# A change to a kernel

A Trainium2 kernel in Tile. Each change is traced through the code before it is run; then its result is given, and at the end why.

## The inputs

From the reference program:

~~~python
D_MODEL = 1024
BATCH = 1
SEQ = 512
DEPTH = 2
N_A_LAYERS = DEPTH // 2
N_B_LAYERS = DEPTH - N_A_LAYERS
D_FF = 2816
RWKV_HEAD = 64
RWKV_HEADS = D_MODEL // RWKV_HEAD
LORA_DECAY = 64
LORA_AAA = 64
LORA_GATE = 160
RWKV_LN_EPS = 64e-5
N_SHIFT_MIX = 6
DIFF_HEAD = 64
DIFF_HEADS = D_MODEL // (2 * DIFF_HEAD)
DIFF_V_HEAD = 2 * DIFF_HEAD
Q_BLOCK = 128
NORM_EPS = 1e-6
SUBLN_EPS = 1e-5
DEPTH_2 = 1
GRID_W = 64
CTX_LEN = 256
MLA_HEADS = 8
MLA_NOPE = 64
MLA_ROPE = 32
MLA_V = 64
Q_LORA = 256
KV_LORA = 128
MLA_WIDTH = MLA_HEADS * MLA_V
NA_HEADS = 8
NA_DIM = 64
NA_KR = 8
NA_KC = 16
NA_WIDTH = NA_HEADS * NA_DIM
ROPE_THETA = 10000.0
EPS = 1e-6
KV_SPLITS = (KV_LORA, MLA_ROPE, NA_WIDTH, NA_WIDTH)
Q_SPLITS = (Q_LORA, MLA_WIDTH, NA_WIDTH, NA_WIDTH, D_MODEL, D_MODEL)
KV_COLS = KV_LORA + MLA_ROPE + 2 * NA_WIDTH
IN_WIDTH = KV_COLS + Q_LORA + MLA_WIDTH + 2 * NA_WIDTH + 2 * D_MODEL
_drawn_inputs = setup_inputs
def setup_inputs(seed=0):
    out = dict(first_inputs(seed))
    for name, value in second_inputs(seed + 1).items():
        if name != "x":
            out[name + "_2"] = value
    return out
def setup_inputs(seed=0):
    import zlib
    import numpy as np
    out = dict(_drawn_inputs(seed))
    spreads = {}
    factors = {'ffn_norm': 3.217,
     'mix_norm': 4.511,
     'rwkv_w1': 8.0,
     'rwkv_w2': 8.0,
     'rwkv_a0': 4.823,
     'rwkv_k_k': 64.0,
     'rwkv_k_a': 8.0,
     'rwkv_ln_g': 53.89,
     'rwkv_ln_b': 50.595,
     'kv_norm': 6.767,
     'k_norm': 8.0,
     'diff_q_norm': 8.0,
     'diff_subln': 64.0,
     'ctx_2': 7.004,
     'c_ctx_2': 2.956,
     'b_mod_2': 8.0,
     'norm_g_2': 8.0,
     'g_cq_2': 8.0,
     'w_uq_2': 6.849,
     'g_ckv_2': 8.0,
     'rpb_2': 64.0}
    for name, (base, spread) in spreads.items():
        noise = np.random.default_rng([zlib.crc32(name.encode()), seed]).standard_normal(out[name].shape)
        drawn = base * np.exp(spread * noise) if base else spread * noise
        out[name] = __import__('jax').numpy.asarray(drawn.astype(out[name].dtype))
    for name, factor in factors.items():
        out[name] = (out[name] * factor).astype(out[name].dtype)
    return out
~~~

## The kernel

This version passes the check below. Parts that the changes do not touch are left out, as marked.

~~~python
import math
from contextlib import ExitStack, contextmanager
import numpy as np
import concourse.bass as bass
import concourse.tile as tile
from concourse import mybir
F32 = mybir.dt.float32
F32R = mybir.dt.float32r
I32 = mybir.dt.int32
AF = mybir.ActivationFunctionType
ALU = mybir.AluOpType
AX = mybir.AxisListType
PSUM = bass.MemoryType.PSUM
DRAM = bass.MemoryType.DRAM
P = 128
T = 512
C = 1024
NK = 8
DFF = 2816
# ... lines 20 to 25 stand in the diff
    "ffn_norm00", "ffn_norm01", "ffn_norm10", "ffn_norm11", "mix0", "mix1",
    "mu0", "mu1", "mu2", "mu3", "mu4", "mu5",
    "a0", "k_k", "k_a", "r_k", "ln_g", "ln_b", "kv_norm",
    "norm_g2", "final_g", "c2", "cc2", "bm0", "bm1", "bm2",
# ... lines 30 to 32 left out
def fm(v):
    return np.ascontiguousarray(np.asarray(v).reshape(-1, P).T)
# ... lines 35 to 41 left out
def pack(inp):
    a = {k: np.asarray(v) for k, v in inp.items()}
    o = {}
    o["xT"] = np.ascontiguousarray(a["x"][0].T.reshape(NK, P, T).transpose(1, 0, 2))
# ... lines 46 to 96 left out
    o["ctxT"] = np.ascontiguousarray(a["ctx_2"][0].T.reshape(NK, P, 256).transpose(1, 0, 2))
# ... lines 98 to 106 left out
def pack_rhs(w):
    k, m = w.shape
    return np.ascontiguousarray(w.reshape(k // P, P, m // T, T).transpose(2, 1, 0, 3).reshape(m // T, P, -1))
def rpb_layout(rpb):
# ... lines 111 to 115 left out
    for b in range(4):
        q = 16 * b + qc[:, None]
        k = KC0[b] + kc[None, :]
        cs = np.clip(q - 8, 0, 48)
# ... lines 120 to 159 left out
class K:
    def __init__(self, tc, es, I):
        self.tc, self.nc, self.I = tc, tc.nc, I
        self.es = es
        pool = lambda name, bufs, **kw: es.enter_context(tc.tile_pool(name=name, bufs=bufs, **kw))
        self.cp = pool("cp", 1)
        self.xp = pool("xp", 8)
        self.hp = pool("hp", 16)
        self.wp = pool("wp", 3)
# ... lines 169 to 174 left out
        for k in range(NK):
            t = self.xp.tile([P, T], F32, tag="x", name=f"x{k}")
            nc.sync.dma_start(t, I["xT"][:, k, :])
            self.x.append(t)
        self.vec = self.cp.tile([P, NV], F32, name="vec")
        nc.scalar.dma_start(self.vec, I["vec"])
        self.cst = self.cp.tile([P, I["cst"].shape[1]], F32, name="cst")
# ... lines 182 to 185 left out
        self.vec2 = self.cp.tile([P, 6], F32, name="vec2")
        nc.scalar.dma_start(self.vec2, I["vec2"])
    @contextmanager
    def phase(self, name, banks=None):
        self.banks = banks or {"A": 2, "B": 3, "C": 3}
        with self.tc.tile_pool(name=name, bufs=1, reuse_waits="tile") as u:
            with self.tc.tile_pool(name=name + "ps", bufs=1, space=PSUM, reuse_waits="tile") as self.ps:
# ... lines 193 to 196 left out
    def unit(self, tag, bufs, dt=F32, w=T):
        self.n += 1
        return self.u.tile([P, w], dt, tag=tag, name=f"{tag}{self.n}", bufs=bufs)
    def hunit(self, dt=F32):
        self.n += 1
        return self.hp.tile([P, T], dt, tag="h", name=f"hl{self.n}")
    def bank(self, tag, name="ps"):
        self.n += 1
        return self.ps.tile([P, T], F32, tag=tag, name=f"{name}{self.n}", bufs=self.banks[tag])
    def stage(self, dt=F32, tag="gn", w=T):
        self.n += 1
        return self.st.tile([P, w], dt, tag=tag, name=f"{tag}{self.n}",
                            bufs={"gn": 3, "h": 2, "sq": 2, "sqa": 1, "R": 1}[tag])
    def small(self, w, tag, bufs=2, dt=F32):
        self.n += 1
        return self.sm.tile([P, w], dt, tag=tag, name=f"{tag}{self.n}", bufs=bufs)
    def tiny(self, w, tag, bufs=2, dt=F32):
        self.n += 1
        return self.u.tile([P, w], dt, tag=tag, name=f"{tag}{self.n}", bufs=bufs)
    def wraw(self, src, n):
        self.n += 1
        raw = self.wp.tile([P, 1024], F32, tag="raw", name=f"raw{self.n}", bufs=3)
        self.nc.sync.dma_start(raw[:, :n * P], src)
        return raw
    def wload(self, src, n, own=False):
        nc = self.nc
        w = n * P
        raw = self.wraw(src, n)
        pool, bufs, tag = (self.u, 1, "own") if own else (self.wp, 3, "w")
        hi = pool.tile([P, 1024], F32R, tag=tag + "hi", name=f"whi{self.n}", bufs=bufs)
        lo = pool.tile([P, 1024], F32R, tag=tag + "lo", name=f"wlo{self.n}", bufs=bufs)
# ... lines 228 to 231 left out
        mm = self.nc.tensor.matmul
        mm(out, wh, xh, start=start, stop=False)
        mm(out, wh, xl, start=False, stop=False)
        mm(out, wl, xh, start=False, stop=stop)
# ... lines 236 to 238 left out
    def proj_steps(self, out, src, hl):
        nk = len(hl)
        for c0 in range(0, nk, 8):
            n = min(8, nk - c0)
            hi, lo = self.wload(src[:, c0 * P:(c0 + n) * P], n)
            for j in range(n):
# ... lines 245 to 252 stand in the diff
            nc.scalar.copy(hi, src)
            nc.vector.tensor_tensor(lo, src, hi.bitcast(F32), op=ALU.subtract)
        else:
# ... lines 256 to 258 left out
    def rsqrt(self, x, w, eps, mul, tag="rq", op=None):
        nc = self.nc
        fam = "rq" if tag == "rtok" else tag
        sm = self.small if tag == "rtok" else self.tiny
        a, y, t = (sm(w, f"{fam}_{n}", bufs=1) for n in "ayt")
        z = self.small(w, tag) if tag == "rtok" else self.tiny(w, tag, bufs=1 if tag == "kn_r" else 2)
        if op is None:
            nc.vector.tensor_scalar(a, x, mul, eps, op0=ALU.mult, op1=ALU.add)
        else:
            nc.vector.tensor_scalar(a, x, eps, None, op0=op)
        s = sm(w, f"{fam}_s", bufs=1, dt=I32)
        nc.vector.tensor_scalar(s, a.bitcast(I32), 1, None, op0=ALU.logical_shift_right)
        nc.vector.tensor_scalar(y.bitcast(I32), s, -1, 0x5f3759df, op0=ALU.mult, op1=ALU.add)
        for i in range(3):
            nc.vector.tensor_tensor(t, y, y, op=ALU.mult)
            nc.vector.scalar_tensor_tensor(t, t, -0.5, a, op0=ALU.mult, op1=ALU.mult)
            nc.vector.scalar_tensor_tensor(z if i == 2 else y, t, 1.5, y, op0=ALU.add, op1=ALU.mult)
        return z
    def rstd_tok(self, acc, n, eps):
        nc = self.nc
        ps = self.bank("A", "ssp")
        for b in range(4):
            nc.tensor.matmul(ps[:, b:b + 1], acc[:, b * P:(b + 1) * P], self.ones[:, 0:1], start=True, stop=True)
        return self.rsqrt(ps[:, 0:4], 4, eps, 1.0 / n, tag="rtok")
    def bcast(self, r, nb, bank="A"):
        nc = self.nc
        pr = self.bank(bank, "rbp")
        d = self.stage(tag="sq")
        d3 = d[:, 0:nb * P].rearrange("p (b t) -> p b t", b=nb)
        nc.vector.tensor_tensor(d3, self.ident.rearrange("p (o t) -> p o t", o=1).broadcast_to([P, nb, P]),
                                r.rearrange("p (b o) -> p b o", o=1).broadcast_to([P, nb, P]), op=ALU.mult)
        for b in range(nb):
            nc.tensor.matmul(pr[:, b * P:(b + 1) * P], self.ones, d[:, b * P:(b + 1) * P], start=True, stop=True)
        R = self.stage(tag="R")
        nc.scalar.copy(R[:, 0:nb * P], pr[:, 0:nb * P])
        return R
    def rstd_bc(self, r):
        return self.bcast(r, 4)
    def ffn(self, pre, l, s, nxt, perm=False):
# ... lines 298 to 300 left out
        with self.phase("ffn") as self.u:
            R = pre.R()
            hh = []
            mod = self.modulation() if (l, s) == (0, 0) else iter(())
            for j in range(NF):
                pg, pu = self.bank("B", "pg"), self.bank("C", "pu")
                self.proj(pg, self.I[f"wi{l}{s}"][j, 0], hl)
                self.proj(pu, self.I[f"wi{l}{s}"][j, 1], hl)
                gn = self.stage()
                nc.vector.tensor_tensor(gn, pg, R, op=ALU.mult)
                nc.scalar.activation(gn, gn, AF.Silu)
                nc.gpsimd.tensor_tensor(gn, gn, R, op=ALU.mult)
                h = self.stage(tag="h")
                nc.vector.tensor_tensor(h, pu, gn, op=ALU.mult)
                next(mod, None)
                hh.append(self.split(h, self.unit("hh", 44, F32R), self.unit("hh", 44, F32R)))
            for _ in mod:
                pass
            for c in range(NK):
                po = self.bank("BC"[c % 2], "po")
                self.proj(po, self.I[f"wo{l}{s}"][c], hh)
                if perm:
                    t = self.stage(tag="h")
# ... lines 324 to 329 left out
    def tok_proj(self, src, hl, tags, use):
        mm = self.nc.tensor.matmul
        ws = [self.wload(src[:, c * 1024:(c + 1) * 1024], 8, c == 3) for c in range(4)]
        for i in range(len(tags)):
            o = self.bank(tags[i], "ptk")
            for k in range(NK):
                xh, xl = hl[k](i)
                s = slice((k % 2) * T, (k % 2) * T + T)
# ... lines 338 to 342 left out
    def head_norm_tok(self, src, hl, rtok, gain, out, tag, ttag="C"):
        nc = self.nc
        ts = []
        ss = self.tiny(32, "hn_ss")
        def use(i, o):
            t = self.unit("hn", 4)
            nc.scalar.activation(t, o, AF.Copy, scale=rtok[:, i:i + 1])
            sq = self.stage(tag="sq")
            nc.gpsimd.tensor_tensor(sq, t, t, op=ALU.mult)
            nc.vector.tensor_reduce(ss[:, i * 8:i * 8 + 8], sq.rearrange("p (h d) -> p h d", h=8), axis=AX.X, op=ALU.add)
            ts.append(t)
        self.tok_proj(src, hl, [tag] * 4, use)
        r = self.rsqrt(ss, 32, NORM_EPS, 1.0 / 64, tag="hn_r")
        for i, t in enumerate(ts):
            t3 = t.rearrange("p (h d) -> p h d", h=8)
            rb = r[:, i * 8:i * 8 + 8].rearrange("p (h o) -> p h o", o=1).broadcast_to([P, 8, 64])
            nc.vector.tensor_tensor(t3, t3, rb, op=ALU.mult)
        for m in range(4):
            pt = self.bank(ttag, "ptr")
            for i in range(4):
                nc.tensor.transpose(pt[:, i * P:(i + 1) * P], ts[i][:, m * P:(m + 1) * P], self.ident)
# ... lines 364 to 366 left out
    def shared_kv(self, pre, nxt):
        nc, I = self.nc, self.I
        self.kd = self.dr.tile([NK, P, T], F32, name="kd")
        self.vd = self.dr.tile([P, 4, C], F32, name="vd")
        hl = self.tok_slices(pre.hl)
        with self.phase("kv") as self.u:
            rtok = pre.rtok()
            pre.R()
            for q in range(2):
                def out(m, pt):
                    k = self.unit("kn", 3)
                    nc.scalar.activation(k, pt, AF.Copy, scale=self.vec2[:, 0:1])
                    nc.sync.dma_start(self.kd[4 * q + m], k)
                self.head_norm_tok(I["w_kvk"][q], hl, rtok, None, out, "B")
            for q in range(2):
                def use(i, o):
                    v = self.unit("vn", 3)
                    nc.scalar.activation(v, o, AF.Copy, scale=rtok[:, i:i + 1])
                    nc.sync.dma_start(self.vd[:, i, q * T:(q + 1) * T], v)
# ... lines 386 to 388 left out
    def mix(self, h, i, k):
        nc = self.nc
        t = self.stage()
        nc.scalar.activation(t, h[k], AF.Copy, scale=self.omu[:, i * 8 + k:i * 8 + k + 1])
        nc.vector.scalar_tensor_tensor(t[:, 1:], h[k][:, :T - 1], self.v(f"mu{i}", k), t[:, 1:], op0=ALU.mult, op1=ALU.add)
        return t
    def time_mix(self, pre, nxt):
        nc, I = self.nc, self.I
        mm = nc.tensor.matmul
        ck = lambda t: t.rearrange("p (c t) -> p c t", t=64)
        mb = lambda mask, n: mask.rearrange("p (o t) -> p o t", o=1).broadcast_to([P, n, 64])
        HR = [slice(0, 64), slice(64, 128)]
        dram = lambda n, s: self.dr.tile(s, F32, name=n)
        xs, bvd, bond = dram("xs", [P, NK, T]), dram("bvd", [NK, P, T]), dram("bond", [NK, P, T])
# ... lines 403 to 405 left out
        XP, XKV, XY, XRB, XBH, XAT, XRT, XW = range(8)
# ... lines 407 to 410 left out
        with self.phase("tm", {"A": 4, "B": 1, "C": 1, "D": 2}) as self.u:
            f = lambda name: self.unit("f", 16)
            tr = lambda: self.unit("tr", 6)
            lw = lambda src, p=P: self.load(self.unit("lw", 3), src, p)
            hun = self.hunit
            R = pre.R()
            c0 = VCOL["mu0"]
            self.omu = self.tiny(48, "omu", bufs=1)
            nc.vector.tensor_scalar(self.omu, self.vec[:, c0:c0 + 48], -1.0, 1.0, op0=ALU.mult, op1=ALU.add)
            oka = self.tiny(8, "oka", bufs=1)
# ... lines 421 to 423 left out
            for m in range(NK):
                h.append(hun())
                nc.vector.scalar_tensor_tensor(h[m], self.x[m], self.v("mix0", m), R, op0=ALU.mult, op1=ALU.mult)
# ... lines 427 to 431 left out
            th, ta = self.unit("th", 2), self.unit("th", 2)
# ... lines 433 to 435 left out
            G = [dict() for _ in range(2)]
            def xunit():
                self.n += 1
                return self.xp.tile([P, T], F32, tag="x", name=f"xu{self.n}")
            def yn():
                self.n += 1
                return self.u.tile([P, 4, T], F32, tag="YN", name=f"YN{self.n}", bufs=1)
            def pre1(g):
                D = G[g]
                gs = slice(g * T, (g + 1) * T)
                w2, a2 = lw(I["w2a"][:, gs], 65), lw(I["a2"][:, gs], 64)
                sig = yn()
                sig = [sig[:, b, :] for b in range(4)]
# ... lines 449 to 454 left out
                for m in range(4):
                    pm = self.bank("A", "pm")
                    mm(pm, a2[0:64, m * P:(m + 1) * P], ta[0:64, :], start=True, stop=True)
                    D["A"].append(hun())
                    nc.scalar.activation(D["A"][m], pm, AF.Sigmoid, bias=self.v("a0", 4 * g + m))
                    yield 860
                D["E"], D["Ei"], D["fs"], D["e0"] = [], [], self.tiny(32, "fs"), self.tiny(32, "e0", bufs=1)
                fs, e0 = ck8(D["fs"]), ck8(D["e0"])
                for m in range(4):
# ... lines 464 to 466 left out
                    e, ei = xunit(), xunit()
# ... lines 468 to 477 left out
            def kout(g, i, src):
                pk = [self.bank("A", "pk") for _ in range(4)]
                G[g]["p%d" % i] = pk
                for c in range(4):
                    wh, wl = self.wload(src[g][:, c * 1024:(c + 1) * 1024], 8)
                    for j in range(2):
                        k = 2 * c + j
                        hi, lo = self.split(self.mix(h, i, k), self.unit("mx", 4, F32R), self.unit("mx", 4, F32R))
# ... lines 486 to 493 stand in the diff
                kk, km = [], []
                for m in range(4):
                    v, pk = 4 * g + m, D["p1"][m]
                    sq = self.stage(tag="sq")
                    nc.scalar.activation(sq, pk, AF.Square, scale=self.v("k_k", v))
                    t = self.stage(tag="h")
                    nc.scalar.activation(t, D["A"][m], AF.Identity, scale=self.v("k_a", v), bias=oka[:, v:v + 1])
                    kk.append(f("kk"))
# ... lines 502 to 524 stand in the diff
                    nc.gpsimd.tensor_tensor(t, D["A"][m], Ei, op=ALU.mult)
                    bt = f("bt")
                    nc.vector.scalar_tensor_tensor(bt, kk[m], -1.0, t, op0=ALU.mult, op1=ALU.mult)
                    a3, e3 = ck(kk[m]), ck(E)
                    nc.vector.tensor_tensor(a3[:, :, 1:64], a3[:, :, 1:64], e3[:, :, 0:63], op=ALU.mult)
                    nc.vector.tensor_tensor(a3[:, :, 0], a3[:, :, 0], ck8(D["e0"])[:, m, :], op=ALU.mult)
                    kt = f("kt")
                    nc.gpsimd.tensor_tensor(kt, km[m], Ei, op=ALU.mult)
                    D["bt"].append(bt)
                    D["kt"].append(kt)
                    self.spill(Xd[g], XAT, m, kk[m])
                    pab = small16(lambda o, c, hd: mm(o, bt[HR[hd], c], kk[m][HR[hd], c], start=True, stop=True))
                    U = self.unit("U", 4)
                    nc.vector.tensor_tensor(ck(U), ck(pab), mb(self.mS, 8), op=ALU.mult)
                    D["U"].append(U)
                    for b in range(2):
                        for hd in range(2):
                            q = 64 * hd + 32 * b
                            nc.sync.dma_start(ABd[g][b, m, hd].rearrange("c s t -> s c t"), ck(U)[q:q + 32, :, 32 * b:32 * b + 32])
                    yield 2200
            def small16(fn):
                p = self.bank("D", "pg")
                for c in range(8):
                    for hd in range(2):
                        fn(p[HR[hd], c * 64:c * 64 + 64], slice(c * 64, c * 64 + 64), hd)
# ... lines 550 to 554 left out
            ident2 = [self.ident[HR[i], HR[i]] for i in range(2)]
# ... lines 556 to 564 left out
            def subst(g):
                self.n += 1
                AL = self.wp.tile([P, 1024], F32, tag="raw", name=f"AL{g}", bufs=3)
                nc.sync.dma_start(AL, ABd[g].rearrange("b m h c s t -> (b m h c) (s t)"))
                A3 = AL.rearrange("p (s t) -> p s t", s=32)
                nc.vector.memset(AL[:, 0:1024:33], 1.0)
                for t in range(1, 32):
                    for i0 in range(0, t, 16):
                        n = min(16, t - i0)
                        w = t - i0
                        tmp = self.stage(tag="h")
                        tv = tmp[:, 0:n * w].rearrange("p (i s) -> p i s", i=n)
                        col = A3[:, i0:t, t].rearrange("p (o s) -> p o s", o=1).broadcast_to([P, n, w])
                        nc.vector.tensor_tensor(tv, A3[:, i0:i0 + n, i0:t], col, op=ALU.mult)
                        nc.vector.tensor_reduce(A3[:, i0:i0 + n, t], tv, axis=AX.X, op=ALU.add)
                    if t % 8 == 7:
                        yield 4000
                nc.sync.dma_start(WLd[g].rearrange("b m h c s t -> (b m h c) (s t)"), AL)
            def rdone(g):
                D = G[g]
                D["rt"] = []
                for m in range(4):
                    v, pr = 4 * g + m, D["p0"][m]
                    rt = f("rt")
                    nc.vector.tensor_tensor(rt, pr, D["E"][m], op=ALU.mult)
                    rk = self.stage(tag="sq")
                    nc.vector.scalar_tensor_tensor(rk, pr, self.v("r_k", v), D["km"][m], op0=ALU.mult, op1=ALU.mult)
                    D["rt"].append(rt)
                    self.spill(Xd[g], XRT, m, rt)
                    pb = self.bank("D", "pb")
                    mm(pb, self.bones, rk, start=True, stop=True)
                    bon = tr()
                    nc.scalar.copy(bon, pb)
                    nc.sync.dma_start(bond[v], bon)
                    yield 860
            def prepb(g):
                D = G[g]
                for m in range(4):
                    self.spill(Xd[g], XBH, m, tokens(D["bt"][m], ident2, tr()))
                    yield 1350
                    self.spill(Xd[g], XRB, m, masked(D["bt"][m], D["rt"][m], self.mI, tr()))
                    yield 1350
            def merge(g):
                D = G[g]
                for m in range(4):
                    U = D["U"][m]
                    for b in range(2):
                        for hd in range(2):
                            q = 64 * hd + 32 * b
                            nc.sync.dma_start(ck(U)[q:q + 32, :, 32 * b:32 * b + 32], WLd[g][b, m, hd].rearrange("c s t -> s c t"))
                    WT = self.stage(tag="h")
                    nc.vector.transpose(WT, U)
                    py = self.bank("D", "pyt")
                    for c in range(8):
                        for hd in range(2):
                            q = 64 * hd
                            mm(py[q + 32:q + 64, c * 32:c * 32 + 32], U[q:q + 32, c * 64 + 32:c * 64 + 64], WT[q:q + 32, c * 64:c * 64 + 32], start=True, stop=True)
                    YT = self.stage(tag="sq")
                    for hd in range(2):
                        q = 64 * hd
                        nc.scalar.copy(YT[q + 32:q + 64, 0:256], py[q + 32:q + 64, 0:256])
                    yield 900
                    pw_ = self.bank("D", "pw12")
                    for c in range(8):
                        for hd in range(2):
                            q = 64 * hd
                            mm(pw_[q:q + 32, c * 32:c * 32 + 32], YT[q + 32:q + 64, c * 32:c * 32 + 32], U[q + 32:q + 64, c * 64 + 32:c * 64 + 64], start=True, stop=True)
                    for hd in range(2):
                        q = 64 * hd
                        nc.vector.tensor_copy(ck(U)[q:q + 32, :, 32:64], pw_[q:q + 32, 0:256].rearrange("p (c t) -> p c t", t=32))
                    self.spill(Xd[g], XW, m, U)
                    yield 900
            def vdone(g):
                G[g]["vt"] = []
                for m in range(4):
                    vt = f("vt")
                    nc.scalar.copy(vt, G[g]["p2"][m])
                    G[g]["vt"].append(vt)
                yield 0
            def prepc(g, ms):
                D = G[g]
                for m in ms:
                    vt = D["vt"][m]
                    bv = tr()
                    self.load(bv, bond[4 * g + m])
                    nc.gpsimd.tensor_tensor(bv, bv, vt, op=ALU.mult)
                    nc.sync.dma_start(bvd[4 * g + m], bv)
                    V = tokens(vt, cent2, tr())
                    yield 1350
                    at, kt, rt = D["at"][m], D["kt"][m], D["rt"][m]
                    pr_ = lambda l, r: (lambda o, c, hd: mm(o, l[HR[hd], c], r[HR[hd], c], start=True, stop=True))
                    t = masked(kt, at, self.mS, tr())
                    yield 1350
                    self.spill(Xd[g], XP, m, prod(t, V, tr()))
                    yield 1350
                    t = tokens(kt, ident2, tr())
                    yield 1350
                    self.spill(Xd[g], XKV, m, prod(t, V, tr()))
                    yield 1350
                    t = masked(kt, rt, self.mI, tr())
# ... lines 665 to 694 stand in the diff
                    nc.sync.dma_start(ld, Xd[g][c])
                    x_ = lambda i: ld[:, i]
                    hp = lambda t, m, hd: t[HR[hd], m, :]
# ... lines 698 to 701 left out
                    if S is None:
                        U3 = x_(XP)
                    else:
                        pu = self.bank("C", "pu")
                        p3 = m4(pu[:, 0:256])
# ... lines 707 to 719 stand in the diff
                        p3 = m4(pss[:, 0:256])
                        each(p3, lambda o, m, hd: mm(o, hp(x_(XBH), m, hd), hp(SA, m, hd), start=True, stop=True))
                        T1 = x_(XKV)
                        if S is not None:
                            T1 = m4(cs("T1"))
                            nc.gpsimd.tensor_tensor(T1, x_(XKV), S, op=ALU.add)
# ... lines 726 to 747 stand in the diff
                for m in range(NK):
                    xg = self.mix(h, 5, m)
                    gw = g1[m // 3][:, (m % 3) * 160:(m % 3) * 160 + 160]
                    mm(p0, gw[:, 0:128], xg, start=m == 0, stop=m == 7)
                    yield 860
                    mm(p1[0:32, :], gw[:, 128:160], xg, start=m == 0, stop=m == 7)
                    yield 860
                self.gs = self.unit("th", 2), self.unit("th", 2)
                nc.scalar.activation(self.gs[0], p0, AF.Sigmoid)
                nc.scalar.activation(self.gs[1][0:32], p1[0:32, :], AF.Sigmoid)
            def final(g):
                D = G[g]
                gs = slice(g * T, (g + 1) * T)
                g2a, g2b = lw(I["g2"][0:128, gs]), lw(I["g2"][128:160, gs], 32)
                D["z"] = []
                for m in range(4):
                    v, ms = 4 * g + m, slice(m * P, (m + 1) * P)
                    pm = self.bank("A", "pm")
                    mm(pm, g2a[:, ms], self.gs[0], start=True, stop=False)
                    yield 860
                    mm(pm, g2b[0:32, ms], self.gs[1][0:32, :], start=False, stop=True)
                    bv = self.load(tr(), bvd[v])
                    z = self.stage()
                    nc.vector.scalar_tensor_tensor(z, D["YN"][:, m, :], self.v("ln_g", v), bv, op0=ALU.mult, op1=ALU.add)
                    nc.vector.scalar_tensor_tensor(z, z, self.v("ln_b", v), pm, op0=ALU.add, op1=ALU.mult)
                    D["z"].append(self.split(z, self.unit("f", 16, F32R), self.unit("f", 16, F32R)))
                    yield 860
            def out_part(g):
                for m in range(NK):
                    if g == 0:
                        self.x[m] = self.load(xunit(), xs[:, m, :])
                    po = self.bank("A", "po")
                    yield from self.proj_steps(po, I["w_o"][g, m], G[g]["z"])
                    nc.vector.tensor_tensor(self.x[m], self.x[m], po, op=ALU.add)
                    if g and nxt is not None:
# ... lines 783 to 798 stand in the diff
            if c is None:
                return
            yield c
            n -= c
    def between(self, lead, *streams):
        fill = self.zipped(*streams)
        debt = 0
        for want in lead:
            debt += want
            while debt > 0:
                c = next(fill, None)
                if c is None:
                    break
                debt -= c
        for _ in fill:
            pass
    def zip(self, *streams):
        for _ in self.zipped(*streams):
            pass
    def zipped(self, *streams):
        st = [[0.0, i, [iter(g) for g in s]] for i, s in enumerate(streams)]
        while st:
            s = min(st)
            while s[2]:
                try:
                    c = next(s[2][0])
                    s[0] += c
                    yield c
                    break
                except StopIteration:
                    s[2].pop(0)
            if not s[2]:
                st.remove(s)
# ... lines 832 to 836 left out
    def diff_attn(self, pre, nxt):
        nc, I = self.nc, self.I
        mm = nc.tensor.matmul
# ... lines 840 to 842 left out
        with self.phase("diff") as self.u:
            rtok = pre.rtok()
            dist, lam = self.unit("dist", 1), self.unit("lam", 1, w=400)
# ... lines 846 to 857 left out
            gq = self.tiny(8, "gq", bufs=1)
# ... lines 859 to 861 left out
            def project(q):
                def out(m, pt):
                    t = self.unit("q", 6)
# ... lines 865 to 867 left out
            def attend(hd):
                kt, vt = self.unit("kt", 2), self.unit("vt", 2)
# ... lines 870 to 872 left out
                o = self.unit("o", 3)
                po = self.bank("B", "po")
                so, rc4 = self.tiny(4, "so"), self.tiny(4, "rc4")
                for i in range(4):
                    n = (i + 1) * P
                    s = slice(i * P, (i + 1) * P)
                    mx, sm = (self.tiny(2, t, bufs=4) for t in ("mx", "sm"))
                    rc, ra = (self.tiny(1, t, bufs=4) for t in ("rc", "ra"))
                    st = []
                    pss = [self.bank("C", "pss")[:, 0:n] for _ in range(2)]
                    for mp in range(2):
                        r = slice(64 * mp, 64 * mp + 64)
                        mm(pss[mp], qs[hd][r, s], kt[r, 0:n], start=True, stop=True)
                    for mp in range(2):
                        st.append(self.unit("s", 6)[:, 0:n])
# ... lines 888 to 907 left out
                sq = self.stage(tag="h")
# ... lines 909 to 921 left out
            pend = []
            def out_part(g, last):
                for m in range(NK):
                    po = self.bank("BC"[m % 2] if last else "A", "po")
                    self.proj(po, I["w_do"][g, m], oh[4 * g:4 * g + 4])
                    nc.vector.tensor_tensor(x[m], x[m], po, op=ALU.add)
                    if last:
                        nxt.add(m)
# ... lines 930 to 936 left out
            out_part(1, nxt is not None)
    def modulation(self):
        nc, I = self.nc, self.I
        mm = nc.tensor.matmul
        sc = self.cp.tile([P, 16], F32, name="sc")
        nc.scalar.activation(sc, self.vec[:, VCOL["c2"]:VCOL["c2"] + 16], AF.Silu)
        self.mod = self.cp.tile([P, 2, 24], F32, name="mod")
        b0 = VCOL["bm0"]
        for t in range(3):
            acc = [self.u.tile([P, C], F32, tag="ma", name=f"ma{t}{j}", bufs=2) for j in range(2)]
            for k in range(NK):
                w = self.u.tile([P, C], F32, tag="mw", name=f"mw{t}{k}", bufs=1)
# ... lines 949 to 957 left out
            for j in range(2):
                for m in range(NK):
                    mm(pm[:, 8 * j + m:8 * j + m + 1], acc[j][:, m * P:(m + 1) * P], self.ones[:, 0:1], start=True, stop=True)
                nc.vector.tensor_tensor(self.mod[:, j, 8 * t:8 * t + 8], pm[:, 8 * j:8 * j + 8], self.vec[:, b0 + 8 * t:b0 + 8 * t + 8], op=ALU.add)
        self.G2 = self.cp.tile([P, 2, 8], F32, name="G2")
# ... lines 963 to 965 left out
    def latent(self, t, w, n, bank="A"):
        nc = self.nc
        mm = nc.tensor.matmul
        acc = None
        for i, (x, _, _, _) in enumerate(t):
            q = self.stage(tag="sqa" if i == 0 else "sq")
            nc.scalar.activation(q[:, 0:w], x, AF.Square)
# ... lines 973 to 976 left out
        nb = w // P
        ps = self.bank(bank, "ssl")
        for b in range(nb):
            mm(ps[:, b:b + 1], acc[:, b * P:(b + 1) * P], self.ones[:, 0:1], start=True, stop=True)
        r = self.rsqrt(ps[:, 0:nb], nb, EPS2, 1.0 / n, tag="ln_r")
        R = self.bcast(r, nb, bank)
        for x, g, hi, lo in t:
            self.nc.vector.scalar_tensor_tensor(x, x, g, R[:, 0:w], op0=ALU.mult, op1=ALU.mult)
            if hi is not None:
                self.split(x, hi, lo)
    def context(self, hun, xun, tr):
        nc, I = self.nc, self.I
# ... lines 989 to 992 left out
        self.kbcd, self.vbcd = dt_("kbcd", [P, 4, W]), dt_("vbcd", [P, 2, T])
# ... lines 994 to 998 left out
        acc = self.stage(tag="sqa")
        for q in range(4):
            sq = acc if q == 0 else self.stage(tag="sq")
            nc.scalar.activation(sq[:, 0:W], cx[2 * q], AF.Square)
            nc.scalar.activation(sq[:, W:2 * W], cx[2 * q + 1], AF.Square)
            if q:
                nc.gpsimd.tensor_tensor(acc, acc, sq, op=ALU.add)
        ps = self.bank("A", "ssc")
        for b in range(2):
            for q in range(2):
                o = q * W + b * P
                nc.tensor.matmul(ps[:, b:b + 1], acc[:, o:o + P], self.ones[:, 0:1], start=q == 0, stop=q == 1)
        r = self.rsqrt(ps[:, 0:2], 2, NORM_EPS, 1.0 / C, tag="ln_r")
        Rc = self.bcast(r, 2, "A")
        hc = []
        for k in range(NK):
            t = self.stage(w=W)
            nc.vector.scalar_tensor_tensor(t, cx[k], self.G2[:, 1, k:k + 1], Rc[:, 0:W], op0=ALU.mult, op1=ALU.mult)
            u = hun(F32R)
# ... lines 1018 to 1020 left out
        yield 1000
        def proj(src, M=P):
            hi, lo = self.wload(src, 8 * M // P)
            p = self.bank("A", "pc")
# ... lines 1025 to 1032 stand in the diff
        nc.scalar.copy(ckv, p[:, 0:W])
        self.latent([(ckv, V2[:, 5:6], None, None)], W, 128)
        nc.sync.dma_start(self.nkcd, ckv)
        yield 1500
        p = yield from proj(I["w_kr"], 64)
        t = self.stage(w=W)
        nc.scalar.copy(t[0:32], p[0:32, 0:W])
        nc.sync.dma_start(self.krcd, t[0:32])
        for m in range(4):
            p = yield from proj(I["w_kb"][m])
            t = self.stage(w=W)
            nc.scalar.copy(t, p[:, 0:W])
            nc.sync.dma_start(self.kbcd[:, m, :], t)
        pv = [self.bank("A", "pvc") for _ in range(2)]
        for c in range(4):
            wh, wl = self.wload(I["w_vb"][0][:, c * 1024:(c + 1) * 1024], 8)
            for j in range(2):
                k, s = 2 * c + j, slice(j * T, (j + 1) * T)
                for b in range(2):
                    xh, xl = (t[:, b * P:(b + 1) * P] for t in hc[k])
                    nc.tensor.matmul(pv[b], xh, wh[:, s], start=k == 0, stop=False)
                    nc.tensor.matmul(pv[b], xh, wl[:, s], start=False, stop=False)
                    nc.tensor.matmul(pv[b], xl, wh[:, s], start=False, stop=k == 7)
            yield 2600
        for b in range(2):
            t = self.stage()
            nc.scalar.copy(t, pv[b])
            nc.sync.dma_start(self.vbcd[:, b, :], t)
    def second(self, pre, out):
        nc, I = self.nc, self.I
        mm = nc.tensor.matmul
# ... lines 1064 to 1069 left out
        with self.phase("ctx") as self.u:
            pre.rtok()
            if not hasattr(self, "vbcd"):
                for _ in self.context(self.hunit, lambda: self.unit("cx", 4), lambda: self.unit("ck", 1)):
                    pass
        with self.phase("sec") as self.u:
            R = pre.R()
            mod = self.mod
            xs2 = self.dr.tile([P, NK, T], F32, name="xs2")
            hl = []
            for k in range(NK):
                nc.sync.dma_start(xs2[:, k, :], x[k])
                t = self.stage()
                nc.vector.scalar_tensor_tensor(t, x[k], self.G2[:, 0, k:k + 1], R, op0=ALU.mult, op1=ALU.mult)
# ... lines 1084 to 1087 left out
            na = lambda dt=F32: self.unit("na", 27, dt)
# ... lines 1089 to 1093 left out
            for m in range(4):
                p = project(I["w_qb"][m], tag="B")
# ... lines 1096 to 1116 left out
            def attend(po, sm, i, parts, scale, vs):
                w = sum(p.shape[-1] for p, _ in parts)
                s = self.unit("s", 3, w=768)
                mx = self.tiny(2, "mx", bufs=4)
# ... lines 1121 to 1172 left out
            def xunit():
# ... lines 1174 to 1233 left out
            for b in range(6):
                pv = self.bank("A", "pva")
# ... lines 1236 to 1323 left out
            R = self.rstd_bc(self.rstd_tok(acc, C, EPS2))
# ... lines 1325 to 1327 left out
class Prep:
# ... lines 1329 to 1349 left out
    def R(self):
# ... lines 1351 to 1356 left out
def build(tc, I, out, stages=STAGES):
# ... lines 1358 to 1389 left out
~~~

## The check

Each version is built for the chip and then run in the instruction-level simulator with its race detector on. The run must end, and the outputs must be finite and agree with the reference within bounds. A version can fail by a data race, a semaphore race, a deadlock, NaN or inf, wrong values, a read of memory that it has not written, or a refusal by the build. The simulator fills memory that was never written with NaN and refuses most reads of bytes that still belong to an earlier tile. Tile gives a tile its slot at its first write; tiles of one tag take their slots in the order in which the code first writes them, while other ready work may be reordered; a deadlock over slots is found when the kernel is built. The race detector takes semaphore waits and drains, with what follows from them, as order. Queue order serves between TensorE's matmuls and transposes, except in the row-tile case below; on another engine it does not order a compute instruction's write after an earlier compute instruction's read, whatever the distance. It also counts as data races, when nothing orders them, two engines on one PSUM bank and 32-partition quadrant, reads included; two matmuls from different row tiles of one tiling mode into one bank and quadrant; and two Pool instructions in which different Q7 cores both read or both write the same 16 partitions, the cores being counted from each operand's start partition. A wait on an engine's compute instruction covers its earlier compute instructions. Most reads of SBUF or PSUM bytes last written under another tensor's name are refused, padding included.

## Change 1, to the kernel above

~~~diff
--- before.py
+++ after.py
@@ -20,6 +20,8 @@
 NF = DFF // P
 FILL = 2
 CTX_FIRST = 18000
+OUT_FIRST = 12000
+CH1, CH2, CH3 = 700, 700, 900
 NORM_EPS = 1e-6
 EPS2 = 1e-6
 VEC1024 = [
@@ -245,8 +247,7 @@
                 k = c0 + j
                 s = slice(j * P, (j + 1) * P)
                 self.mm3(out, hi[:, s], lo[:, s], hl[k][0], hl[k][1], k == 0, k == nk - 1)
-                if j % 2:
-                    yield 1280
+                yield 640
     def split(self, src, hi, lo, scale=None):
         nc = self.nc
         if scale is None:
@@ -486,8 +487,7 @@
                         for m in range(4):
                             s = slice(j * T + m * P, j * T + (m + 1) * P)
                             self.mm3(pk[m], wh[:, s], wl[:, s], hi, lo, k == 0, k == 7)
-                            if m % 2:
-                                yield 1280
+                            yield 640
             def kdone(g):
                 D = G[g]
                 ssb = self.bank("D", "ssb")
@@ -502,23 +502,28 @@
                     nc.scalar.activation(kk[m], pk, AF.Copy, scale=self.v("k_k", v))
                     km.append(hun())
                     nc.vector.tensor_tensor(km[m], pk, t, op=ALU.mult)
-                    for b in range(4):
-                        o = b * 8 + 2 * m
-                        mm(ssb[:, o:o + 2], sq[:, b * P:(b + 1) * P], self.ind2, start=True, stop=True)
+                    headsums(ssb, m, sq)
                     yield 860
                 D["kr"] = self.rsqrt(ssb[:, 0:32], 32, 1e-24, None, tag="kn_r", op=ALU.max)
                 D["at"], D["bt"], D["kt"], D["km"], D["U"] = kk, [], [], km, []
+            def headsums(ps, m, sq):
+                for b in range(4):
+                    o = b * 8 + 2 * m
+                    mm(ps[:, o:o + 2], sq[:, b * P:(b + 1) * P], self.ind2, start=True, stop=True)
+            def headbc(r, m):
+                L = self.stage(tag="sq")
+                lb = r.rearrange("p (b m h) -> p b m h", b=4, m=4)[:, :, m, :]
+                nc.vector.tensor_copy(L.rearrange("p (b h d) -> p b h d", b=4, h=2),
+                                      lb.rearrange("p b (h o) -> p b h o", o=1).broadcast_to([P, 4, 2, 64]))
+                pr = self.bank("D", "pr")
+                for b in range(4):
+                    mm(pr[:, b * P:(b + 1) * P], L[:, b * P:(b + 1) * P], self.ident, start=True, stop=True)
+                return pr
             def knorm(g):
                 D = G[g]
                 kk, km, r = D["at"], D["km"], D["kr"]
                 for m in range(4):
-                    L = self.stage(tag="sq")
-                    lb = r.rearrange("p (b m h) -> p b m h", b=4, m=4)[:, :, m, :]
-                    nc.vector.tensor_copy(L.rearrange("p (b h d) -> p b h d", b=4, h=2),
-                                          lb.rearrange("p b (h o) -> p b h o", o=1).broadcast_to([P, 4, 2, 64]))
-                    pr = self.bank("D", "pr")
-                    for b in range(4):
-                        mm(pr[:, b * P:(b + 1) * P], L[:, b * P:(b + 1) * P], self.ident, start=True, stop=True)
+                    pr = headbc(r, m)
                     E, Ei = D["E"][m], D["Ei"][m]
                     nc.vector.tensor_tensor(kk[m], kk[m], pr, op=ALU.mult)
                     t = self.stage(tag="h")
@@ -665,30 +670,13 @@
                     yield 1350
                     self.spill(Xd[g], XY, m, prod(V, t, tr()))
                     yield 1350
-            cs = lambda name: self.tiny(256, "cs", bufs=6)
+            cs = lambda name: self.tiny(256, "cs", bufs=5)
             m4 = lambda t: t.rearrange("p (m t) -> p m t", m=4)
             def chain(g):
                 D = G[g]
                 YN = D["YN"] = yn()
                 fs = ck8(D["fs"])
                 S = None
-                pend = []
-                def group_norm(cp, Y):
-                    sq = self.stage(tag="sq")
-                    nc.scalar.activation(sq, Y, AF.Square)
-                    pv = self.bank("D", "pv2")
-                    for j in range(4):
-                        mm(pv[:, 2 * j:2 * j + 2], sq[:, j * P:(j + 1) * P], self.ind2, start=True, stop=True)
-                    r = self.rsqrt(pv[:, 0:8], 8, 64e-5, 1.0 / 64, tag="gn_r")
-                    L = self.stage(tag="R")
-                    yield 700
-                    nc.vector.tensor_copy(L.rearrange("p (j d) -> p j d", d=64), r.rearrange("p (j o) -> p j o", o=1).broadcast_to([P, 8, 64]))
-                    pr = self.bank("D", "pr")
-                    for j in range(4):
-                        mm(pr[:, j * P:(j + 1) * P], L[:, j * P:(j + 1) * P], self.ident, start=True, stop=True)
-                    o = YN[:, :, cp * P:(cp + 1) * P].rearrange("p m (c t) -> p c m t", c=2)
-                    v4 = lambda t: t.rearrange("p (c m t) -> p c m t", c=2, m=4)
-                    nc.vector.tensor_tensor(o, v4(Y), v4(pr), op=ALU.mult)
                 for c in range(8):
                     self.n += 1
                     ld = self.u.tile([P, 8, 4, 64], F32, tag="ld", name=f"ld{self.n}", bufs=2)
@@ -707,13 +695,13 @@
                         each(p3, lambda o, m, hd: mm(o, hp(x_(XAT), m, hd), hp(S, m, hd), start=True, stop=True))
                         U3 = m4(cs("U"))
                         nc.vector.tensor_tensor(U3, p3, x_(XP), op=ALU.add)
-                        yield 1000
+                        yield CH1
                     psa = self.bank("C", "psa")
                     p3 = m4(psa[:, 0:256])
                     each(p3, lambda o, m, hd: mm(o, hp(x_(XW), m, hd), hp(U3, m, hd), start=True, stop=True))
                     SA = m4(cs("SA"))
                     nc.vector.tensor_copy(SA, p3)
-                    yield 1000
+                    yield CH2
                     Sn = None
                     if c < 7:
                         pss = self.bank("C", "pss")
@@ -726,22 +714,28 @@
                         Sn = m4(cs("S"))
                         nc.vector.tensor_tensor(Sn, p3, T1, op=ALU.add)
                         nc.vector.tensor_tensor(Sn, Sn, fs[:, :, c:c + 1].broadcast_to([P, 4, 64]), op=ALU.mult)
-                        yield 700
-                    if c % 2 == 0:
-                        py = self.bank("B", "py")
-                        Y = self.stage(tag="sqa")
-                    yo = slice((c % 2) * 256, (c % 2) * 256 + 256)
-                    p3 = m4(py[:, yo])
+                    py = self.bank("B", "py")
+                    p3 = m4(py[:, 0:256])
                     def f_y(o, m, hd):
                         if S is not None:
                             mm(o, hp(S, m, hd), hp(x_(XRT), m, hd), start=True, stop=False)
                         mm(o, hp(SA, m, hd), hp(x_(XRB), m, hd), start=S is None, stop=True)
                     each(p3, f_y)
-                    nc.vector.tensor_tensor(m4(Y[:, yo]), p3, x_(XY), op=ALU.add)
+                    nc.vector.tensor_tensor(YN[:, :, c * 64:c * 64 + 64], p3, x_(XY), op=ALU.add)
                     S = Sn
-                    if c % 2:
-                        yield from group_norm(c // 2, Y)
-                    yield 700
+                    yield CH3
+            def gnorm(g):
+                YN = G[g]["YN"]
+                ps = self.bank("D", "pv2")
+                for m in range(4):
+                    sq = self.stage(tag="sq")
+                    nc.scalar.activation(sq, YN[:, m, :], AF.Square)
+                    headsums(ps, m, sq)
+                    yield 430
+                r = self.rsqrt(ps[:, 0:32], 32, 64e-5, 1.0 / 64, tag="kn_r")
+                for m in range(4):
+                    nc.vector.tensor_tensor(YN[:, m, :], YN[:, m, :], headbc(r, m), op=ALU.mult)
+                    yield 860
             def glora():
                 g1 = [lw(I["g1"][:, q * 480:min(1280, (q + 1) * 480)]) for q in range(3)]
                 p0, p1 = self.bank("A", "pg0"), self.bank("A", "pg1")
@@ -783,16 +777,18 @@
                         nxt.add(m)
             run = self.zip
             run([pre1(0), kout(0, 1, I["w_k"]), kdone(0)])
+            run([knorm(0)], [kout(0, 0, I["w_r"]), rdone(0)])
+            run([subst(0)], [prepb(0)], [kout(0, 2, I["w_v"]), vdone(0)])
+            run([prepc(0, [0, 1])], [pre1(1), kout(1, 1, I["w_k"])])
+            run([prepc(0, [2, 3]), merge(0)], [kdone(1), kout(1, 0, I["w_r"]), rdone(1)])
+            self.between(chain(0), [knorm(1), self.zipped([subst(1)], [prepb(1)])], [kout(1, 2, I["w_v"]), vdone(1)])
+            ctx = self.context(hun, xunit, tr)
+            run([merge(1), prepc(1, range(4))], [gnorm(0), glora(), self.some(ctx, CTX_FIRST)])
+            o0 = out_part(0)
             with self.tc.manual_schedule(engines={nc.tensor.engine}):
-                run([knorm(0)], [kout(0, 0, I["w_r"]), rdone(0)])
-                run([subst(0)], [prepb(0)], [kout(0, 2, I["w_v"]), vdone(0)])
-                run([prepc(0, [0, 1])], [pre1(1), kout(1, 1, I["w_k"])])
-                run([prepc(0, [2, 3]), merge(0)], [kdone(1), kout(1, 0, I["w_r"]), rdone(1)])
-                self.between(chain(0), [knorm(1), self.zipped([subst(1)], [prepb(1)])], [kout(1, 2, I["w_v"]), vdone(1)])
-                ctx = self.context(hun, xunit, tr)
-                run([merge(1), prepc(1, range(4))], [glora(), self.some(ctx, CTX_FIRST)])
-                self.between(chain(1), [ctx, final(0), out_part(0)])
-                run([final(1), out_part(1)])
+                self.between(chain(1), [ctx, final(0), self.some(o0, OUT_FIRST)])
+            run([gnorm(1)], [o0])
+            run([final(1), out_part(1)])
     def some(self, g, n):
         while n > 0:
             c = next(g, None)
@@ -1025,8 +1021,8 @@
             for k in range(NK):
                 s_ = slice(k * M, (k + 1) * M)
                 self.mm3(p[0:M, 0:W], hi[:, s_], lo[:, s_], hc[k][0], hc[k][1], k == 0, k == 7)
-                if k % 4 == 3:
-                    yield 1280
+                if k % 2:
+                    yield 640
             return p
         p = yield from proj(I["w_ckv"][0])
         ckv = tr()[:, 0:W]
~~~

### Trace

1. The hunks, in order.
 - New constants `OUT_FIRST`, `CH1`, `CH2`, `CH3`. `CH1`, `CH2` and `CH3` are yield weights only; `OUT_FIRST` is the budget that `self.some` takes.
 - `proj_steps` and `kout` yield 640 after every step instead of 1280 after every second one.
 - `kdone` calls `headsums` (D bank, 32 columns).
 - `headbc` takes over `knorm`'s body: stage "sq", one D bank.
 - "cs" goes from 6 to 5 slots. `chain` loses `group_norm` and its Y in "sqa". Each chunk now takes its own `py` in bank B (one slot) and writes YN directly.
 - New `gnorm`: D banks, "sq", the `kn_r` tiles, YN in place.
 - The phases are regrouped. `manual_schedule` now covers only the `between` of chain(1), and `out_part(0)` is split over two runs.
 - `context` yields 640 four times instead of 1280 twice.

2. Yield changes. `proj_steps` yields 8 × 640 = 5120, the same sum as 4 × 1280. `kout` has four m steps per k, 2560 as before. The matmul order inside each group is unchanged. Other streams may now fall between the matmuls of an accumulation group, but each group owns its bank, since bank tiles are whole [P,512] F32 banks. No foreign start flag can clear its bits.

3. `headsums` and `headbc` as closures. Both are defined in `time_mix` before any generator body runs. The column is `o = b*8 + 2*m`; `headbc` views r as (b m h) with b=4, m=4, h=2, so the offset is b*8+2m+h. The layouts match.

4. "cs" at 5 slots. For c=0 the first writes are SA0, Sn0. For c=1 they are U1, SA1, T1, Sn1, while S0 stays live until py1. The tiles are S0, U1, SA1, T1, Sn1: five, and not all of them are live at once. For c=2, U2 takes a slot already released: U1 ends at the psa matmuls, and S0 at py1, which is traced before U2. At c=7 no T1 or Sn is made. It fits even in cyclic order, where U2 takes S0's slot.

5. The `py` bank. c=0 writes columns 0:256, DVE reads them into YN, then c=1 reuses the slot after that read. With S present, the first matmul of an (m, hd) block has `start=True` and the second accumulates immediately. A later block's start clears bits for the bank and its quadrants, but earlier blocks are finished and keep their data. hd=0 and hd=1 lie on output partitions 0-63 and 64-127, so the two row tiles touch different quadrants.

6. Operands of the YN write. `YN[:, :, c*64:c*64+64]` is [P,4,64]; p3 is [P,4,64] in PSUM and `x_(XY)` is [P,4,64] in SBUF. VectorE gets one PSUM input. Chunks 0 to 7 cover columns 0 to 511, so every byte is written before `gnorm` reads it.

7. Numbers of `gnorm`. For each m it squares YN[:, m, :] and sums 64 partitions per head for each token. The old code did this for two chunks at a time, with tokens as output partitions. The 1/64 factor and 64e-5 are kept. `op=None` takes the mult/add branch. The result multiplies YN in place with `headbc`'s PSUM tile, again one PSUM input. The identity matmul turns L into per-head rows, as in `knorm`. `final` reads YN afterwards: gnorm(0) is traced before final(0), gnorm(1) before final(1).

8. The `kn_r` tiles, one slot each. Would gnorm(0) overwrite `kr` of group 1? knorm(1) is drained in the earlier `between`, so its reads are traced first and the new z waits for them. gnorm(1) follows gnorm(0)'s readers.

9. D banks in `run([merge(1), prepc(1)...], [gnorm(0), ...])`. `pv2` holds one of two slots over four yields, while merge's `pyt` and `pw12` cycle through the other, each evacuated by ScalarE or VectorE. The `pr` tiles come after `rsqrt` has read `pv2`. No cycle appears. "sq" has two slots and every holder ends within a few instructions.

10. The YN slot (bufs=1). YN1's first write is now at c=0 of chain(1) and must wait for YN0's last reader, the m=3 product in final(0). py1 of c=1 waits for that YN1 write. In trace order py1 comes after 700+900+700+700 = 3000 of lead. The fill is then still in `ctx`: 1000+2560+1500+2560+10240 = 17860, so CTX_FIRST also takes one 2600 step, and 7800 remains. final(0) is thus traced after py1. If TensorE were pinned to trace order, py1 would precede the `pm` matmuls it depends on: a cycle.

11. Does the passing code settle that pinning? There the same slot is written by `group_norm` at c=1. Y of c=2 needs the "sqa" slot, freed by that write, and the c=3 `pv2` matmuls need that Y. They are traced at lead 2400+4100+3400+2700 = 12600. final(0)'s last read needs its eighth resume, after 7800+7×860 = 13820. Strict trace order would deadlock the passing version as well, if that read needs a matmul traced after them. The printed lines do not support strict pinning. If ready TensorE work may pass a blocked matmul, ctx and final(0) use A banks, "gn", "tr" and "f", none held by chain(1), so YN0 is released and chain(1) proceeds.

12. Split `out_part(0)`. One generator `o0` continues across runs. `self.x[m]` loads keep their order, and out_part(1) starts after `o0` is drained. gnorm(1) shares only "sq" and D with nothing that waits on it. G[1]["YN"] stays live to final(1), with no later YN tile.

13. Weighing. Data order and arithmetic close. The riskiest new access is chain(1)'s write of `YN[:, :, c*64:c*64+64]` into the single YN slot at c=0. It would deadlock under a strict TensorE order, but the 12600 against 13820 count in the passing version seems to speak against that reading. The forecast is a pass, with deadlock as the clear alternative.

Verdict before the run: it passes the check (chance of passing: 56 in 100).

### Result

The version deadlocked.

~~~text
DeadlockException: Deadlock detected!
Tile lw1263_8365 (needed by I-8366, InstDMACopy from kernel.py::829) is waiting for a slot of tag 'lw' of pool 'tm' (bufs=3); all of that tag's slots are held by lw1165_7850, lw1166_7852, lw1262_8363.
Tile ld1144_7714 (needed by I-7715, InstDMACopy from kernel.py::683) is waiting for a slot of tag 'ld' of pool 'tm' (bufs=2); all of that tag's slots are held by ld1127_7587, ld1134_7640.
Tile tr1275_8394 (needed by I-8395, InstDMACopy from kernel.py::829) is waiting for a slot of tag 'tr' of pool 'tm' (bufs=6); all of that tag's slots are held by tr1171_7870, tr1182_7925, tr1192_7961, tr1206_8029, tr1265_8370, tr1270_8382.
Tile YN1126_7586 (needed by I-7639, InstTensorTensor from kernel.py::724) is waiting for a slot of tag 'YN' of pool 'tm' (bufs=1); all of that tag's slots are held by YN759_5300.
Tile py1143_7696 (needed by I-7697, InstMatmult from kernel.py::721) is waiting for a slot of tag 'B' of pool 'tmps' (bufs=1); all of that tag's slots are held by py1133_7630.
Tile whi1228_8161 (needed by I-8163, InstTensorCopy from kernel.py::230) is waiting for a slot of tag 'whi' of pool 'wp' (bufs=3); all of that tag's slots are held by whi1149_7740, whi1216_8075, whi1225_8139.
Tile raw1240_8239 (needed by I-8240, InstDMACopy from kernel.py::221) is waiting for a slot of tag 'raw' of pool 'wp' (bufs=3); all of that tag's slots are held by raw1228_8159, raw1231_8181, raw1234_8203.
If the tiles on a line above must be live at the same time, raise bufs= for their tag or give some of them another tag.
  line 1381, in kernel: with tile.TileContext(nc, schedule_with_timeline_sim=True) as tc:
~~~

## Trying a fix

Step 10 found it. `YN1126`'s first write, I-7639, waits for `YN759`, read until `final(0)`; it also keeps `py1133`, so `py1143`'s matmul I-7697 blocks pinned TensorE before `final(0)`'s `pm` products. Those must be traced ahead of `chain(1)`; a second YN slot would cost 8 KiB.

~~~diff
--- before.py
+++ after.py
@@ -785,7 +785,8 @@
             ctx = self.context(hun, xunit, tr)
             run([merge(1), prepc(1, range(4))], [gnorm(0), glora(), self.some(ctx, CTX_FIRST)])
+            run([final(0)])
             o0 = out_part(0)
             with self.tc.manual_schedule(engines={nc.tensor.engine}):
-                self.between(chain(1), [ctx, final(0), self.some(o0, OUT_FIRST)])
+                self.between(chain(1), [ctx, self.some(o0, OUT_FIRST)])
             run([gnorm(1)], [o0])
             run([final(1), out_part(1)])
~~~

`final(0)` follows `gnorm(0)`, `glora` and `prepc(1)`, and nothing in it needs `chain(1)`, so YN0 is released before pinned work depends on it. The new risk is bank A: paused `ctx` holds two `pv` banks, leaving two of four for `pm`, enough if slots come from a free pool. The 16 "f" slots hold eight z tiles per group. A numerical or race fault in the unreached part stays possible, but a pass is likely. Chance of passing: 82 in 100.

The patched version passed the check.

The pass confirms that tracing `final(0)` before the block cures the deadlock; it does not show which slot rule Tile follows in bank A, and the patched version was not run on a chip. "Those must be traced ahead of `chain(1)`" is too strong: ahead of I-7697 would do, or a second YN slot if SBUF has the room, which the printed lines do not show. The patch gives up `final(0)` as fill beside `chain(1)`, and its matmuls are no longer pinned.

## Why change 1 failed

The deciding rule is that `manual_schedule(engines={nc.tensor.engine})` holds this block's TensorE work to trace order; the code line, read with the deadlock message, bears that out. `whi1149_7740`, which `ctx` loads after I-7697 is traced, is still held, although its products add to banks that `ctx` already holds. Before the change, Y in "sqa" emptied `py` without touching the YN slot, and `group_norm` first wrote YN at c=1. A wait for that slot therefore did not hold bank B at chunk 0.

On a chip. The build stops while the instructions are being ordered, so no program exists and nothing reaches a chip.

The trace in hindsight. Step 10 derived the cycle correctly. Step 11 dropped it: "The printed lines do not support strict pinning". It preferred the reading in which ready matmuls pass a blocked one, though `manual_schedule(engines={nc.tensor.engine})` stands around exactly this `between`. Step 13 repeated that choice.

Step 11's numbers recount as stated: 12600 of lead, and 7800 + 7×860 = 13820 before the last YN read in `final(0)`. The older kernel passed all the same: that read is VectorE's and does not read `pm`, and its "gn" slot, one of three, needs only the m=0 `pm` products, which are traced before 12600.

Step 2 has a small slip that does no harm: the printed caller of `proj_steps` passes the four entries of `G[g]["z"]`, so the sum is 4 × 640 = 2560, again the same as 2 × 1280.

To carry over. When a tile's first write inside a `manual_schedule` block for TensorE has to wait for a slot, find the last reader of the slot's previous holder and check whether that reader needs a matmul traced after one that the write blocks. Take the pinned order as real unless printed code refutes it.
